# A change to a kernel

A Trainium2 kernel in raw Bass. Each change is traced through the code before it is run; then its result is given, and at the end why.

## The inputs

From the reference program:

~~~python
D_MODEL = 1024
BATCH = 1
SEQ = 512
DEPTH = 1
PLE_DIM = 256
EPS = 1e-6
NEG = -1e30
GDN_HEADS = 4
GDN_DK = 128
GDN_DV = 128
GDN_CONV = 4
GDN_CHUNK = 64
NSA_HEADS = 8
NSA_GROUPS = 2
NSA_HPG = NSA_HEADS // NSA_GROUPS
NSA_DK = 64
NSA_DV = 64
CMP_LEN = 32
CMP_STRIDE = 16
CMP_HIDDEN = 256
SEL_BLOCK = 64
SEL_TOPN = 16
SEL_QCHUNK = 64
WINDOW = 512
WIN_QBLOCK = 128
FORCED_SCORE = 1e9
D_FF = 2816
FFN_CONV = 3
IN_SPLITS = (
    GDN_HEADS * GDN_DK,
    GDN_HEADS * GDN_DK,
    GDN_HEADS * GDN_DV,
    GDN_HEADS * GDN_DV,
    GDN_HEADS,
    GDN_HEADS,
    NSA_HEADS * NSA_DK,
    NSA_GROUPS * NSA_DK,
    NSA_GROUPS * NSA_DV,
    NSA_GROUPS * NSA_DK,
    NSA_GROUPS * NSA_DV,
    NSA_GROUPS * NSA_DK,
    NSA_GROUPS * NSA_DV,
    NSA_HEADS * 3,
    2 * D_MODEL,
)
D_IN = sum(IN_SPLITS)
ATTN_HEADS = 8
HEAD_DIM = 64
ATTN_WIDTH = ATTN_HEADS * HEAD_DIM
CONV_GROUPS = 8
CONV_CH = D_MODEL - ATTN_WIDTH
MIX_WIDTH = ATTN_WIDTH + CONV_CH
CONV_KERNEL = 31
def setup_inputs(seed=0):
    out = dict(first_inputs(seed))
    for name, value in second_inputs(seed + 1).items():
        if name != "x":
            out[name + "_2"] = value
    return out
def setup_inputs(seed=0):
    import zlib
    import numpy as np
    out = dict(_drawn_inputs(seed))
    spreads = {}
    factors = {'cmp_pos_k': 8.0,
     'conv_ffn_b': 3.507,
     'mix_norm_g_2': 8.0,
     'conv_b_2': 17.282,
     'conv_ln_g_2': 29.021,
     'conv_ln_b_2': 29.453,
     'ffn_norm_g_2': 6.796,
     'final_norm_g_2': 21.391,
     'rel_bias_2': 2.708}
    for name, (base, spread) in spreads.items():
        noise = np.random.default_rng([zlib.crc32(name.encode()), seed]).standard_normal(out[name].shape)
        drawn = base * np.exp(spread * noise) if base else spread * noise
        out[name] = __import__('jax').numpy.asarray(drawn.astype(out[name].dtype))
    for name, factor in factors.items():
        out[name] = (out[name] * factor).astype(out[name].dtype)
    return out
~~~

## The kernel

This version passes the check below. Parts that the changes do not touch are left out, as marked.

~~~python
from contextlib import ExitStack
import numpy as np
import concourse.bass as bass
from concourse import mybir
F32 = mybir.dt.float32
F32R = mybir.dt.float32r
BF16 = mybir.dt.bfloat16
ALU = mybir.AluOpType
ACT = mybir.ActivationFunctionType
AX = mybir.AxisListType.X
P = 128
D = 1024
S = 512
DC = D // P
T = S // P
EPS = 1e-6
LN_EPS = 1e-5
NEG = -1e30
GH = 4
C = 64
NH, NG, DK = 8, 2, 64
R = NH // NG
CMP_LEN, CMP_STRIDE, CMP_HID = 32, 16, 256
NC = S // CMP_STRIDE - 1
# ... lines 25 to 27 left out
CT = 31
CC = 512 // P
# ... lines 30 to 37 left out
PIECE0, SEG0, NB, NSEG, NPIECE, NEXT = {}, {}, {}, {}, {}, {}
# ... lines 39 to 50 left out
RING0, _n = {}, 0
for _name, _, _, _ in PHASES:
    if _name in RING:
        RING0[_name] = _n
# ... lines 55 to 70 left out
def build(nc, wstream, xT, pT, cols_d, ident_d, causal_d, consts_d, cneg_d, c01_d, alibi_d, krow_d, crow_d,
          wsm_d, w1k_d, w1v_d, w2_d, bias2_d, out):
    with ExitStack() as ctx:
        def sb(name, shape, dt=F32, scope=ctx):
            return scope.enter_context(nc.sbuf_tensor(name, shape, dt))
        def sem(name):
            return ctx.enter_context(nc.semaphore(name))
        hT = sb("hT", [P, DC, S])
        AH = sb("AH", [P, DC, S], F32R)
        AL = sb("AL", [P, DC, S], F32R)
# ... lines 81 to 84 left out
        ones = sb("ones", [P, P])
        ident = sb("ident", [P, P])
        RR = sb("RR", [P, S])
        SQ = sb("SQ", [P, 2, S])
# ... lines 89 to 92 left out
        def col(name, j=0, n=1):
            if isinstance(j, int):
                return cols[:, COLS[name] + j:COLS[name] + j + n]
            return cols[:, bass.ds(j + COLS[name], n)]
# ... lines 97 to 105 left out
        with ExitStack() as x:
# ... lines 107 to 110 left out
            OFF = sb("OFF", [P, T, GH, P], F32, x)
            QK = sb("QK", [P, T, GH, P], F32, x)
            ST = sb("ST", [P, 2, GH, P], F32, x)
# ... lines 114 to 121 left out
            EX = sb("EX", [P, 4, T, GH], F32, x)
            GC = sb("GC", [P, T, GH], F32, x)
            BG = sb("BG", [P, T, GH], F32, x)
            RO = sb("RO", [P, T, GH], F32, x)
# ... lines 126 to 130 left out
        with ExitStack() as x:
            QT = sb("QT", [P, NH, S], F32, x)
            KT = sb("KT", [P, 2, NG, S], F32, x)
            V1 = sb("V1", [P, T, 2 * P], F32, x)
            KC = sb("KC", [P, NG, 32], F32, x)
            VB = sb("VB", [P, NG, R * DK], F32, x)
            W2 = sb("W2", [P, 4, DK], F32, x)
            SC = sb("SC", [P, T, NH, 32], F32, x)
# ... lines 139 to 150 left out
            Y = sb("Y", [P, T, NH * DK], F32, x)
# ... lines 152 to 166 left out
        with ExitStack() as x:
            MB2 = sb("MB2", [P, P], F32, x)
            QT2 = sb("QT2", [P, 4, S], F32, x)
            KT2 = sb("KT2", [P, 4, S], F32, x)
            V2 = sb("V2", [P, T, 512], F32, x)
            BT = sb("BT", [P, NH, 256], F32, x)
            PR2 = sb("PR2", [P, 4, S], F32, x)
            PT2 = sb("PT2", [P, 4, S], F32, x)
            Y2 = sb("Y2", [P, T, 512], F32, x)
            UG = sb("UG", [P, CC, S + CT - 1], F32, x)
            CU = sb("CU", [P, CC, S], F32, x)
# ... lines 178 to 183 stand in the diff
        seg_done = sem("seg_done")
        bank_free = sem("bank_free")
        N_CON, N_NSA = 3, 6
        x_landed, cols_landed, con_landed = [sem(f"x{q}_landed") for q in range(4)], sem("cols_landed"), sem("con_landed")
        ident_landed = sem("ident_landed")
        nsa_landed, w1_landed, p_landed, blk2_landed = (sem("nsa_landed"), sem("w1_landed"),
                                                         sem("p_landed"), sem("blk2_landed"))
        set_up, ws_split = sem("set_up"), sem("ws_split")
        rc_ready, rows_ps = sem("rc_ready"), sem("rows_ps")
        sq_ready, sq_used, ms_ready = sem("sq_ready"), sem("sq_used"), sem("ms_ready")
        rt_ready, rr_ready, h_ready, y0_saved = sem("rt_ready"), sem("rr_ready"), sem("h_ready"), sem("y0_saved")
# ... lines 195 to 201 stand in the diff
            def mark(self, ins):
                ins.then_inc(self.sem, 1)
                self.n += 1
            def wait(self, back=0):
                self.eng.wait_ge(self.sem, self.n - back)
            def link(self, ins):
                self.mark(ins)
                self.wait()
        def staged(ph, last):
            return NB[ph] if not last else (NB[NEXT[ph]] if NEXT[ph] else None)
        def pairs(eng, ph, body, first=0):
            n = NPIECE[ph] // 2
            if n - first > 2:
                with eng.Fori(first, n - 1) as i:
                    body(i, False)
            else:
                for i in range(first, n - 1):
                    body(i, False)
            body(n - 1, True)
        def stage_hi(act, ph, i, b, last):
            if staged(ph, last) is None:
                return
            n = staged(ph, last) * P
            act.wait_ge(raw_landed[b], 16 * (PIECE0[ph] // 2 + 2) + i * 16)
            act.wait_ge(seg_done, SEG0[ph] + NSEG[ph] * (b + 1) + i * (2 * NSEG[ph]))
            nc.scalar.activation(WH[b][:, 0:n], RAW[b][:, 0:n], ACT.Copy).then_inc(w_hi_done, 1)
        def stage_lo(dve, ph, i, b, last):
            if staged(ph, last) is None:
                return
            n = staged(ph, last) * P
            dve.wait_ge(w_hi_done, PIECE0[ph] + b + 3 + i * 2)
            nc.vector.tensor_tensor(WL[b][:, 0:n], RAW[b][:, 0:n], WH[b][:, 0:n].bitcast(F32),
                                    ALU.subtract).then_inc(w_lo_done, 1)
        def weights_ready(pe, ph, i, b):
            pe.wait_ge(w_lo_done, PIECE0[ph] + b + 1 + i * 2)
        def product(out_, b, j0, n, xh, xl, start=True, stop=True, ready=None):
            for k in range(n):
                if ready:
                    ready(k)
                w = slice((j0 + k) * P, (j0 + k + 1) * P)
                nc.tensor.matmul(out_, WH[b][:, w], xh[:, k, :], start=start and k == 0, stop=False)
                nc.tensor.matmul(out_, WH[b][:, w], xl[:, k, :], start=False, stop=False)
                last = nc.tensor.matmul(out_, WL[b][:, w], xh[:, k, :], start=False,
                                        stop=stop and k == n - 1)
            return last
        def turned(out_, x, eye):
            return nc.tensor.transpose(out_, x, eye)
# ... lines 249 to 255 left out
        def column_sums(sq, first, last):
            for t in range(T):
                ins = nc.tensor.matmul(ps[:, 7, t:t + 1], sq[:, t * P:(t + 1) * P], ones[:, 0:1],
# ... lines 259 to 304 left out
        def y_bank(m):
            return ps[:, m % 7, :]
# ... lines 307 to 332 left out
        def seg_ready(eng, ph, s, i=0, per=4):
            eng.wait_ge(seg_done, SEG0[ph] + s + 1 + i * per)
        def feature_major(pe, ph, xh, xl, new=None):
            def body(i, last):
                for b in range(2):
                    weights_ready(pe, ph, i, b)
                    for s in range(2):
                        c = 2 * b + s
                        bank_ready(pe, ph, c, i)
                        product(ps[:, ring(ph, c), :], b, 8 * s, DC, xh, xl).then_inc(seg_done, 1)
# ... lines 343 to 346 left out
            for k in range(DC):
                pe.wait_ge(in_lo, 8 * new + k + 1)
                for s in range(2):
                    ins = product(ps[:, ring(ph, s), :], 0, 8 * s + k, 1, xh[:, k:k + 1, :], xl[:, k:k + 1, :],
# ... lines 351 to 496 left out
        def bank_read(eng, ph, c, i=0):
            eng.wait_ge(bank_free, 4 + RING0[ph] + c + 1 + i * 4)
        def qkv_act(act):
            def body(i, last):
                for b in range(2):
                    for s in range(2):
                        c = 2 * b + s
                        seg_ready(act, "qkv", c, i)
                        nc.scalar.mul(flat(Tm[:, c, :, :]), ps[:, ring("qkv", c), :],
                                      col("cqkv", (c * 4 + 3) + i * 16)).then_inc(conv_base, 1)
                    for s in range(2):
                        c = 2 * b + s
                        bank_read(act, "qkv", c, i)
                        nc.scalar.activation(chunks(QKV, c, i), Tm[:, c:c + 1, :, :].rearrange("p c a b -> p c (a b)"),
                                             ACT.Silu).then_inc(silu_done, 1)
                    stage_hi(act, "qkv", i, b, last)
# ... lines 513 to 572 left out
        def qkv_dve(dve):
            def body(i, last):
                for b in range(2):
                    for s in range(2):
                        c = 2 * b + s
                        y = flat(Tm[:, c, :, :])
                        dve.wait_ge(conv_base, c + 1 + i * 4)
                        for j in range(1, 4):
                            if j > 1:
                                dve.wait_ge(conv_step, 2 * c + j - 1 + i * 8)
                            nc.vector.scalar_tensor_tensor(
                                y[:, j:S], ps[:, ring("qkv", c), 0:S - j], col("cqkv", (c * 4 + 3 - j) + i * 16),
                                y[:, j:S], ALU.mult, ALU.add).then_inc(conv_step if j < 3 else bank_free, 1)
                    stage_lo(dve, "qkv", i, b, last)
# ... lines 587 to 593 left out
        def gdn_dve(dve, own):
# ... lines 595 to 620 left out
            for t in range(T):
                o = 4 * (t % 2)
                dve.wait_ge(rows_done, t + 1)
                for h in range(GH):
                    ins = vec.scalar_tensor_tensor(Tm[:, t, h, :], ps[:, o, h * P:(h + 1) * P], GC[:, t, h:h + 1],
# ... lines 626 to 648 left out
            for t in range(T):
                tok = slice(t * P, (t + 1) * P)
# ... lines 651 to 656 left out
            for c in range(S // C):
# ... lines 658 to 664 left out
                for h in range(GH):
                    ins = vec.scalar_tensor_tensor(ST[:, (c + 1) % 2, h, :], ST[:, c % 2, h, :], EX[:, 2 + c % 2, t, h:h + 1],
# ... lines 667 to 669 left out
            for t in range(T):
                dve.wait_ge(o_sq, t + 1)
                ins = vec.tensor_reduce(RO[:, t, :], OFF[:, t, :, :], AX, ALU.add)
# ... lines 673 to 676 left out
            for t in range(T):
                vec.tensor_tensor(AT[:, t, :, :], AT[:, t, :, :], RO[:, t, :].unsqueeze(2).to_broadcast([P, GH, P]),
                                  ALU.mult).then_inc(on_ready, 1)
            bank_read(dve, "z", 3)
            for t in range(T):
                tok = slice(t * P, (t + 1) * P)
# ... lines 683 to 686 left out
                vec.scalar_tensor_tensor(tmp, ps[:, 4 + t % 2, :].rearrange("p (h n) -> p h n", h=GH), col("gdn"),
                                         ZS[:, :, tok], ALU.mult, ALU.mult).then_inc(yt_ready, 1)
                dve.wait_ge(yt_hi, t + 1)
                vec.tensor_tensor(YAL[:, :, tok], tmp, YAH[:, :, tok].bitcast(F32), ALU.subtract).then_inc(yt_lo, 1)
        def gdn_pool(pool):
# ... lines 692 to 695 left out
            for lev in range(1, 6):
                m = CS[:, CON["level"] + lev * P:CON["level"] + (lev + 1) * P].unsqueeze(1).to_broadcast([P, GH, P])
                for t in range(T):
                    pool.wait_ge(at_ready, T)
# ... lines 700 to 715 stand in the diff
            for b in range(2):
                weights_ready(pe, "ncmp", 0, b)
                bank_ready(pe, "ncmp", b)
                product(ps[:, ring("ncmp", b), :], b, 0, DC, AH, AL).then_inc(seg_done, 1)
            weights_ready(pe, "nk", 0, 0)
            for s in range(2):
                bank_ready(pe, "nk", s)
                product(ps[:, ring("nk", s), :], 0, 8 * s, DC, AH, AL).then_inc(seg_done, 1)
        def nv_pe(pe, c):
            pe.wait_ge(w_lo_done, PIECE0["nv"] + 1)
            bank_ready(pe, "nv", c)
            for t in (2 * c, 2 * c + 1):
                tok = slice(t * P, (t + 1) * P)
                o = ps[:, ring("nv", c), (t % 2) * 256:(t % 2) * 256 + 256]
                for k in range(DC):
                    w = slice(k * 256, (k + 1) * 256)
                    nc.tensor.matmul(o, AH[:, k, tok], WH[1][:, w], start=k == 0, stop=False)
                    nc.tensor.matmul(o, AL[:, k, tok], WH[1][:, w], start=False, stop=False)
                    last = nc.tensor.matmul(o, AH[:, k, tok], WL[1][:, w], start=False, stop=k == DC - 1)
            last.then_inc(seg_done, 1)
# ... lines 736 to 741 left out
        def nsa_proj_dve(dve):
            for m in range(4):
                seg_ready(dve, "nq", m)
                for s in range(2):
                    ins = nc.vector.tensor_scalar(QT[0:DK, 2 * m + s, :], ps[s * DK:(s + 1) * DK, ring("nq", m), :],
# ... lines 747 to 751 left out
            for x in range(2):
                dve.wait_ge(seg_done, SEG0["ncmp"] + x + 1)
                pos = cols[:, COLS["posk" if x == 0 else "posv"]:][:, 0:16]
                for g in range(NG):
                    src = ps[g * DK:(g + 1) * DK, ring("ncmp", x), :].rearrange("p (n k j) -> p j k n", k=8, j=2)
                    for par in range(2):
                        half = slice(par * DK, (par + 1) * DK)
                        for late in range(2):
                            ins = nc.vector.tensor_tensor(
# ... lines 761 to 765 left out
            for x in range(2):
                seg_ready(dve, "nk", x)
                for g in range(NG):
                    ins = nc.vector.tensor_copy(KT[0:DK, x, g, :], ps[g * DK:(g + 1) * DK, ring("nk", x), :])
# ... lines 770 to 903 left out
        def nsa_dve(dve, own):
# ... lines 905 to 972 left out
            for qt in range(T):
                tok = slice(qt * P, (qt + 1) * P)
# ... lines 975 to 977 left out
        def mix_pe(pe):
            pe.wait_ge(yb_lo, T)
            pe.wait_ge(yt_lo, T)
            def body(i, last):
                for b in range(2):
                    weights_ready(pe, "mix", i, b)
                    y_h, y_l = (YAH, YAL) if b == 0 else (YBH, YBL)
                    bank_ready(pe, "mix", 2 * b, i)
                    product(ps[:, ring("mix", 2 * b), :], b, 0, DC, AH, AL).then_inc(seg_done, 1)
                    bank_ready(pe, "mix", 2 * b + 1, i)
                    product(ps[:, ring("mix", 2 * b + 1), :], b, DC, 4, y_h, y_l).then_inc(seg_done, 1)
# ... lines 989 to 991 left out
        def mix_act(act):
            def body(i, last):
                for b in range(2):
                    seg_ready(act, "mix", 2 * b, i)
                    nc.scalar.activation(SQ[:, b, :], ps[:, ring("mix", 2 * b), :], ACT.Tanh, scale=0.5).then_inc(gate_ready, 1)
                    stage_hi(act, "mix", i, b, last)
                act.wait_ge(mix_sum, i + 1)
                nc.scalar.activation(at(GHI, i), TMP[:, 0:1, :], ACT.Copy, scale=0.5).then_inc(mix_hi, 1)
            pairs(act, "mix", body)
        def mix_dve(dve):
            def body(i, last):
# ... lines 1003 to 1048 left out
        def up_pe(pe, ph, j):
            pe.wait_ge(in_lo, 8 * j + 1)
            def body(i, last):
                for b in range(2):
                    weights_ready(pe, ph, i, b)
                    for s in range(2):
                        bank_ready(pe, ph, 2 * b + s, i)
                        product(ps[:, ring(ph, 2 * b + s), :], b, 8 * s, DC, AH, AL).then_inc(seg_done, 1)
# ... lines 1057 to 1059 left out
        def up_act(act):
            def body(i, last):
                for b in range(2):
                    for s, buf in enumerate((CG, CV)):
                        seg_ready(act, "up", 2 * b + s, i)
                        nc.scalar.activation(buf[:, b, :], ps[:, ring("up", 2 * b + s), :], ACT.Identity,
                                             bias=col("cffnb", (2 * b + s) + i * 4),
                                             scale=col("cffn", (6 * b + 3 * s + 2) + i * 12)).then_inc(up_base, 1)
                    stage_hi(act, "up", i, b, last)
                    bank_read(act, "up", 2 * b, i)
                    nc.scalar.activation(CG[:, b, :], CG[:, b, :], ACT.Gelu_apprx_tanh).then_inc(up_gelu, 1)
                    act.wait_ge(up_prod, b + 1 + i * 2)
                    nc.scalar.activation(at(HH, i * 2 + b), CG[:, b:b + 1, :], ACT.Copy).then_inc(hid_hi, 1)
            pairs(act, "up", body)
        def up_dve(dve):
            def body(i, last):
# ... lines 1076 to 1093 left out
        def up2_act(act):
            def body(i, last):
                for b in range(2):
                    seg_ready(act, "up2", 2 * b, i)
                    nc.scalar.activation(CG[:, b, :], ps[:, ring("up2", 2 * b), :], ACT.Silu).then_inc(up_gelu, 1)
                    stage_hi(act, "up2", i, b, last)
                    bank_read(act, "up2", 2 * b + 1, i)
                    nc.scalar.activation(at(HH, i * 2 + b), CG[:, b:b + 1, :], ACT.Copy).then_inc(hid_hi, 1)
            pairs(act, "up2", body)
        def up2_dve(dve):
            def body(i, last):
                for b in range(2):
                    dve.wait_ge(up_gelu, FC + b + 1 + i * 2)
                    seg_ready(dve, "up2", 2 * b + 1, i)
                    nc.vector.tensor_tensor(CG[:, b, :], CG[:, b, :], ps[:, ring("up2", 2 * b + 1), :],
                                            ALU.mult).then_inc(bank_free, 2)
                    stage_lo(dve, "up2", i, b, last)
                    dve.wait_ge(hid_hi, FC + b + 1 + i * 2)
                    nc.vector.tensor_tensor(at(HL, i * 2 + b), CG[:, b:b + 1, :], at(HH, i * 2 + b).bitcast(F32),
                                            ALU.subtract).then_inc(hid_lo, 1)
# ... lines 1114 to 1120 left out
        def down_seg(eng, ph, m):
            eng.wait_ge(seg_done, m * 2 + (SEG0[ph] + 2))
        def down_act(act):
            def chunk(m, par, last):
                stage_hi(act, "down", m, 0, last)
                down_seg(act, "down", m)
                square_in(act, 3, m, par, ps[:, 0:1, :] if last else at(ps, m))
                stage_hi(act, "down", m, 1, last)
            down_chunks(act, chunk)
        def down_dve(dve):
            def chunk(m, par, last):
                stage_lo(dve, "down", m, 0, last)
                if isinstance(m, int) and m == 0:
                    dve.wait_ge(sq_ready, 8 * 3 + 1)
                    nc.vector.tensor_copy(YX[:, :], ps[:, 0, :]).then_inc(y0_saved, 1)
                stage_lo(dve, "down", m, 1, last)
# ... lines 1137 to 1144 stand in the diff
                b, i = m % 2, m // 2
                weights_ready(pe, "ple", i, b)
                bank_ready(pe, "ple", 2 * b, i)
                if m == 0:
                    pe.wait_ge(h_ready, 8 + max(ring("ple", 0), ring("ple", 1)) + 1)
                product(ps[:, ring("ple", 2 * b), :], b, 0, 2, PH, PL).then_inc(seg_done, 1)
                bank_ready(pe, "ple", 2 * b + 1, i)
                product(ps[:, ring("ple", 2 * b + 1), :], b, 2, DC, AH, AL,
                        ready=(lambda k: pe.wait_ge(in_lo, 8 * 2 + k + 1)) if m == 0 else None).then_inc(seg_done, 1)
            add_gathered(pe, 4)
        def ple_act(act):
            act.wait_ge(p_landed, 16)
            nc.scalar.activation(PH[:, :, :], PX[:, :, :], ACT.Copy).then_inc(ph_ready, 1)
            for m in range(DC):
                act.wait_ge(h_ready, 8 + m + 1)
                nc.scalar.activation(AH[:, m, :], hT[:, m, :], ACT.Copy).then_inc(in_hi, 1)
            for m in range(DC):
                b, i = m % 2, m // 2
                seg_ready(act, "ple", 2 * b + 1, i)
                if m >= 2:
                    bank_read(act, "ple", 2 * b + 1, i - 1)
                nc.scalar.activation(GP[:, b, :], ps[:, ring("ple", 2 * b + 1), :], ACT.Tanh, scale=0.5).then_inc(e_gate, 1)
                stage_hi(act, "ple", i, b, m >= 6)
                act.wait_ge(bank_free, 4 + RING0["ple"] + 2 * m + 2)
                square_in(act, 4, m, b, E[:, m:m + 1, :])
        def ple_input(dve):
            for m in range(DC + 1):
                if m < DC:
                    post_chunk(dve, 1, m, "ffn_post", YX[:, :] if m == 0 else y_bank(m))
                if m == 1:
                    dve.wait_ge(ph_ready, 1)
                    nc.vector.tensor_tensor(PL[:, :, :], PX[:, :, :], PH[:, :, :].bitcast(F32), ALU.subtract).then_inc(pl_ready, 1)
                if m >= 1:
                    dve.wait_ge(in_hi, 8 * 2 + m)
                    nc.vector.tensor_tensor(AL[:, m - 1, :], hT[:, m - 1, :], AH[:, m - 1, :].bitcast(F32),
                                            ALU.subtract).then_inc(in_lo, 1)
        def ple_dve(dve):
            for m in range(DC):
                b, i = m % 2, m // 2
                dve.wait_ge(e_gate, m + 1)
                nc.vector.tensor_scalar(GP[:, b, :], GP[:, b, :], 0.5, 0.5, ALU.mult, ALU.add).then_inc(e_half, 1)
                dve.wait_ge(e_half, m + 1)
                nc.vector.tensor_tensor(E[:, m, :], GP[:, b, :], ps[:, ring("ple", 2 * b), :], ALU.mult).then_inc(bank_free, 2)
# ... lines 1188 to 1202 stand in the diff
            for b in range(2):
                weights_ready(pe, "v2", 0, b)
                for t in range(T):
                    tok = slice(t * P, (t + 1) * P)
                    if b == 0:
                        bank_ready(pe, "v2", t)
                    for k in range(4):
                        w = slice(k * 512, (k + 1) * 512)
                        o, kk = ps[:, ring("v2", t), :], 4 * b + k
                        nc.tensor.matmul(o, AH[:, kk, tok], WH[b][:, w], start=kk == 0, stop=False)
                        nc.tensor.matmul(o, AL[:, kk, tok], WH[b][:, w], start=False, stop=False)
                        last = nc.tensor.matmul(o, AH[:, kk, tok], WL[b][:, w], start=False, stop=kk == DC - 1)
                    if t % 2:
                        last.then_inc(seg_done, 1)
# ... lines 1217 to 1224 stand in the diff
                pe.wait_ge(p2_ready, u + 1)
                if u >= 2:
                    pe.wait_ge(pt2_sb, u - 1)
                for kt in range(qt + 1):
                    last = turned(ps[:, 4 + u % 2, kt * P:(kt + 1) * P], PR2[:, u % 4, kt * P:(kt + 1) * P], ident[:, :])
                last.then_inc(pt2_ps, 1)
            def values(u):
                qt, h = UNITS2[u]
                pe.wait_ge(pt2_sb, u + 1)
                if u >= 4 and h % 2 == 0:
                    pe.wait_ge(o3_done, u // 2 - 1)
                for kt in range(qt + 1):
# ... lines 1237 to 1242 stand in the diff
            for u in range(n + 1):
                if u + 2 < n:
                    scores(u + 2)
                if u < n:
# ... lines 1247 to 1269 stand in the diff
                    pe.wait_ge(h_ready, 25)
                product(y_bank(m), m // 2 % 2, 8 * (m % 2), DC, AH, AL).then_inc(seg_done, 1)
            add_gathered(pe, 6)
        def blk2_act(act):
            for c in range(CC):
                i, b = c // 2, c % 2
                seg_ready(act, "glu", 2 * b + 1, i)
                if c >= 2:
# ... lines 1278 to 1287 stand in the diff
                n = (UNITS2[u][0] + 1) * P
                act.wait_ge(pt2_ps, u + 1)
                if u >= 4:
                    act.wait_ge(o3_ps, u - 3)
                nc.scalar.copy(PT2[:, u % 4, 0:n], ps[:, 4 + u % 2, 0:n]).then_inc(pt2_sb, 1)
            for u, (qt, h) in enumerate(UNITS2):
                n, pair = (qt + 1) * P, u // 2
                act.wait_ge(s2_max, u + 1)
                if u >= 4:
# ... lines 1297 to 1318 stand in the diff
                act.wait_ge(cu_ready, c + 1)
                nc.scalar.activation(AH[:, 4 + c, :], CU[:, c, :], ACT.Copy).then_inc(cu_hi, 1)
            for m in range(DC):
                act.wait_ge(h_ready, 25 + m)
                square_in(act, 6, m, m % 2, hT[:, m:m + 1, :])
                if m % 2:
# ... lines 1325 to 1330 stand in the diff
                dve.wait_ge(glu_gate, c + 1)
# ... lines 1332 to 1337 stand in the diff
            def taps(n):
# ... lines 1339 to 1347 stand in the diff
            for p in range(NPIECE["qk2"]):
                i, b = p // 2, p % 2
                for s in range(2):
                    c = 2 * b + s
                    seg_ready(dve, "qk2", c, i)
                    if i == 0:
                        ins = vec.tensor_scalar(QT2[:, c, :], ps[:, ring("qk2", c), :], DK ** -0.5, None, ALU.mult)
# ... lines 1355 to 1380 stand in the diff
                dve.wait_ge(o3_ps, 2 * pair + 2)
                own.link(vec.reciprocal(RL2[:, b, :], LS2[:, pair % 4, :]))
                y = Y2[:, qt, h * DK:(h + 2) * DK].rearrange("p (x d) -> p x d", x=2)
                vec.tensor_tensor(y, ps[:, 6 + b, 0:2 * DK].rearrange("p (x d) -> p x d", x=2),
                                  RL2[:, b, :].unsqueeze(2).to_broadcast([P, 2, DK]), ALU.mult).then_inc(o3_done, 1)
            n = len(UNITS2)
            top(0)
            top(1)
            for u in range(n + 1):
                if u + 2 < n:
# ... lines 1391 to 1412 stand in the diff
            for m in range(DC):
                seg_ready(dve, "wo2", m)
                vec.tensor_tensor(hT[:, m, :], hT[:, m, :], y_bank(m), ALU.add).then_inc(h_ready, 1)
                if m >= 2:
                    gather(dve, 6, m - 1, (m - 1) % 2)
# ... lines 1418 to 1423 stand in the diff
                act.wait_ge(h_ready, m + 33)
                square_in(act, 7, m, par, at(hT, m))
                stage_hi(act, "down2", m, 1, last)
            down_chunks(act, chunk)
        def down2_dve(dve):
            def chunk(m, par, last):
                stage_lo(dve, "down2", m, 0, last)
                down_seg(dve, "down2", m)
                nc.vector.tensor_tensor(at(hT, m), at(hT, m), ps[:, 0:1, :] if last else at(ps, m), ALU.add).then_inc(h_ready, 1)
                stage_lo(dve, "down2", m, 1, last)
# ... lines 1434 to 1436 left out
        def out_dve(dve):
            for m in range(DC):
                if m >= 2:
                    dve.wait_ge(out_stored[m % 2], 16 * (m // 2))
                nc.vector.scalar_tensor_tensor(TMP[:, m % 2, :], hT[:, m, :], col("final", m), RR[:, :], ALU.mult,
# ... lines 1442 to 1445 left out
        def first_lo(dve, b):
            dve.wait_ge(w_hi_done, b + 1)
            nc.vector.tensor_tensor(WL[b][:, :], RAW[b][:, :], WH[b][:, :].bitcast(F32), ALU.subtract).then_inc(w_lo_done, 1)
# ... lines 1449 to 1484 left out
        def _(pool):
            pool.memset(ones[:, :], 1.0).then_inc(set_up, 1)
            gdn_pool(pool)
            pool.wait_ge(yt_lo, T)
            nc.gpsimd.tensor_copy(MB[:, 0, :], ident[:, :]).then_inc(mb_ready, 1)
# ... lines 1490 to 1496 left out
            pool.dma_start(W1[0][:, :, :], w1k_d).then_inc(w1_landed, 16)
            pool.dma_start(W1[1][:, :, :], w1v_d).then_inc(w1_landed, 16)
            pool.wait_ge(seg_done, SEG0["ple"])
            pool.dma_start(PX[:, :, :], pT.rearrange("(c p) s -> p c s", p=P)).then_inc(p_landed, 16)
# ... lines 1501 to 1506 stand in the diff
            act.dma_start(ident[:, :], ident_d).then_inc(ident_landed, 16)
            for dst, src in ((NG_T[:, :], causal_d), (CS[:, :], consts_d), (WSR[:, :], wsm_d)):
                act.dma_start(dst, src).then_inc(con_landed, 16)
            for m in range(DC):
# ... lines 1511 to 1547 left out
        def _(dve):
            own = Own(dve, dve_own)
# ... lines 1550 to 1616 left out
def shape_tables():
# ... lines 1618 to 1625 left out
    ident = np.eye(P, dtype=np.float32)
# ... lines 1627 to 1675 left out
    consts, ident, causal, cneg, c01, alibi, krow, crow = shape_tables()
# ... lines 1677 to 1679 left out
    vec = lambda x: x.reshape(-1, P).T
# ... lines 1681 to 1698 left out
    bias = a["rel_bias_2"][t5_bucket(np.maximum(q + P - kk, 0))].transpose(0, 2, 1)
# ... lines 1700 to 1718 left out
~~~

## The check

Each version is built for the chip and then run in the instruction-level simulator with its race detector on. The run must end, and the outputs must be finite and agree with the reference within bounds. A version can fail by a data race, a semaphore race, a deadlock, NaN or inf, wrong values, a read of memory that it has not written, or a refusal by the build. The simulator fills memory that was never written with NaN and refuses most reads of bytes that still belong to an earlier tile.

## Change 1, to the kernel above

~~~diff
--- before.py
+++ after.py
@@ -178,6 +178,8 @@
             NM2 = sb("NM2", [P, 4, 1], F32, x)
             LS2 = sb("LS2", [P, 4, 2], F32, x)
             RL2 = sb("RL2", [P, 2, 2], F32, x)
+            B2 = sb("B2", [P, CC], F32, x)
+            VC = sb("VC", [P, T], F32, x)
         ps = ctx.enter_context(nc.psum_tensor("ps", [P, 8, 512], F32))
         raw_landed = [sem(f"raw{b}_landed") for b in range(2)]
         w_hi_done, w_lo_done = sem("w_hi_done"), sem("w_lo_done")
@@ -195,7 +197,7 @@
         in_tmp, in_hi, in_lo = sem("in_tmp"), sem("in_hi"), sem("in_lo")
         out_ready, out_stored = sem("out_ready"), [sem(f"out_stored{b}") for b in range(2)]
         post_tmp = sem("post_tmp")
-        dve_own, act_own, pool_own = sem("dve_own"), sem("act_own"), sem("pool_own")
+        dve_own = sem("dve_own")
         class Own:
             def __init__(self, eng, sem_):
                 self.eng, self.sem, self.n = eng, sem_, 0
@@ -700,16 +702,16 @@
                     if lev > 1:
                         pool.wait_ge(y_ps, 4 * (lev - 1) + t + 1)
                     nc.gpsimd.tensor_tensor(OFF[:, t, :, :], AT[:, t, :, :], m, ALU.mult).then_inc(off_ready, 1)
-        comp_ready, z_ready, hid_ps, hid_ready, kv_c_ps, kv_c_sb = (sem(n) for n in (
-            "comp_ready", "z_ready", "hid_ps", "hid_ready", "kv_c_ps", "kv_c_sb"))
+        hid_ps, hid_ready, kv_c_ps, kv_c_sb = (sem(n) for n in (
+            "hid_ps", "hid_ready", "kv_c_ps", "kv_c_sb"))
         cs_ps, cs_max, cs_exp, cs_pr, cp_ps, cp_sb, co_ps, co_done = (sem(n) for n in (
             "cs_ps", "cs_max", "cs_exp", "cs_pr", "cp_ps", "cp_sb", "co_ps", "co_done"))
         s_ps, s_max, p_ready, pt_ps, o2_ps, o2_done = (sem(n) for n in (
             "s_ps", "s_max", "p_ready", "pt_ps", "o2_ps", "o2_done"))
         pt_sb = [sem(f"pt_sb{b}") for b in range(2)]
         yb_ps, yb_hi, yb_lo, mb_ready = (sem(n) for n in ("yb_ps", "yb_hi", "yb_lo", "mb_ready"))
-        gate_ready, mix_sum, mix_hi, mix_lo, mix_ab = (sem(n) for n in (
-            "gate_ready", "mix_sum", "mix_hi", "mix_lo", "mix_ab"))
+        gate_ready, mix_sum, mix_hi, mix_lo = (sem(n) for n in (
+            "gate_ready", "mix_sum", "mix_hi", "mix_lo"))
         UNITS = [(qt, h, x) for qt in reversed(range(T)) for h in range(NH) for x in range(2)]
         def nsa_proj_pe(pe):
             feature_major(pe, "nq", AH, AL)
@@ -1137,8 +1139,8 @@
                 if not isinstance(m, int) or m:
                     gather(dve, 3, m, par)
             down_chunks(dve, chunk)
-        ph_ready, pl_ready, e_gate, e_half, e_ready = (sem(n) for n in (
-            "ph_ready", "pl_ready", "e_gate", "e_half", "e_ready"))
+        ph_ready, pl_ready, e_gate, e_half = (sem(n) for n in (
+            "ph_ready", "pl_ready", "e_gate", "e_half"))
         def ple_pe(pe):
             pe.wait_ge(pl_ready, 1)
             for m in range(DC):
@@ -1188,15 +1190,22 @@
                 stage_lo(dve, "ple", i, b, m >= 6)
                 if m:
                     gather(dve, 4, m, b)
-        glu_gate, u_done, bt_ready, b_added, s2_ps, s2_max, p2_ready = (sem(n) for n in (
-            "glu_gate", "u_done", "bt_ready", "b_added", "s2_ps", "s2_max", "p2_ready"))
+        glu_gate, b_added, s2_ps, s2_max, p2_ready = (sem(n) for n in (
+            "glu_gate", "b_added", "s2_ps", "s2_max", "p2_ready"))
         pt2_ps, pt2_sb, o3_ps, o3_done, y2_ps, y2_hi, y2_lo = (sem(n) for n in (
             "pt2_ps", "pt2_sb", "o3_ps", "o3_done", "y2_ps", "y2_hi", "y2_lo"))
-        taps_begun, tap_done, conv_biased, mu_ps, centred, csq_ready, var_ps, var_ready, var_root, normed, cu_ready, cu_hi, cu_lo = (
-            sem(n) for n in ("taps_begun", "tap_done", "conv_biased", "mu_ps", "centred", "csq_ready", "var_ps", "var_ready",
-                             "var_root", "normed", "cu_ready", "cu_hi", "cu_lo"))
+        prod_ready = sem("prod_ready")
+        taps_begun, tap_done, last_tap_done, mu_ps, mu_ready, centred, csq_ready = (sem(n) for n in (
+            "taps_begun", "tap_done", "last_tap_done", "mu_ps", "mu_ready", "centred", "csq_ready"))
+        var_ps, var_ready, var_root, var_rec, var_rows, normed, cu_ready, cu_hi, cu_lo = (sem(n) for n in (
+            "var_ps", "var_ready", "var_root", "var_rec", "var_rows", "normed", "cu_ready", "cu_hi", "cu_lo"))
         UNITS2 = [(qt, h) for qt in reversed(range(T)) for h in range(NH)]
-        TAPS = [(j, c) for j in range(CT) for c in range(CC)]
+        DVE_CC = CC // 2
+        TAPS = [(j, c) for j in range(CT) for c in range(DVE_CC)]
+        LATE_TAPS = [(j, c) for j in range(CT) for c in range(DVE_CC, CC)]
+        U_MEAN, U_SQUARE, U_VAR, U_ROWS = 3, 9, 12, 16
+        def y2_bank(qt):
+            return (0, 1, 2, 4)[qt]
         def blk2_pe(pe):
             feature_major(pe, "glu", AH, AL, new=3)
             feature_major(pe, "qk2", AH, AL)
@@ -1217,8 +1226,11 @@
             def scores(u):
                 qt, h = UNITS2[u]
                 n, r = (qt + 1) * P, slice((h % 2) * DK, (h % 2 + 1) * DK)
-                pe.wait_ge(p2_ready, u - 3) if u >= 4 else pe.wait_ge(bank_free, 4 + RING0["up2"])
-                nc.tensor.matmul(ps[:, u % 4, 0:n], QT2[r, h // 2, qt * P:n], KT2[r, h // 2, 0:n], start=True,
+                if u >= 3:
+                    pe.wait_ge(p2_ready, u - 2)
+                else:
+                    bank_read(pe, "v2", (u - RING0["v2"]) % 4)
+                nc.tensor.matmul(ps[:, u % 3, 0:n], QT2[r, h // 2, qt * P:n], KT2[r, h // 2, 0:n], start=True,
                                  stop=True).then_inc(s2_ps, 1)
             def turn(u):
                 qt, h = UNITS2[u]
@@ -1237,6 +1249,19 @@
                     last = nc.tensor.matmul(ps[:, 6 + u // 2 % 2, (h % 2) * DK:(h % 2 + 1) * DK], PT2[:, u % 4, kt * P:(kt + 1) * P],
                                             V2[:, kt, h * DK:(h + 1) * DK], start=kt == 0, stop=kt == qt)
                 last.then_inc(o3_ps, 1)
+            def norm_mean():
+                pe.wait_ge(tap_done, len(TAPS))
+                pe.wait_ge(last_tap_done, len(LATE_TAPS))
+                for c in range(CC):
+                    last = nc.tensor.matmul(ps[:, 3, :], ones[:, :], CU[:, c, :], start=c == 0, stop=c == CC - 1)
+                last.then_inc(mu_ps, 1)
+            def norm_var():
+                pe.wait_ge(csq_ready, 1)
+                for c in range(CC):
+                    for t in range(T):
+                        last = nc.tensor.matmul(ps[:, 3, t:t + 1], UG[:, c, t * P:(t + 1) * P], ones[:, 0:1],
+                                                start=c == 0 and t == 0, stop=c == CC - 1 and t == T - 1)
+                last.then_inc(var_ps, 1)
             n = len(UNITS2)
             scores(0)
             scores(1)
@@ -1247,23 +1272,32 @@
                     turn(u)
                 if u:
                     values(u - 1)
+                if u == U_MEAN:
+                    norm_mean()
+                if u == U_VAR:
+                    norm_var()
+                if u == U_ROWS:
+                    pe.wait_ge(var_rec, 1)
+                    for t in range(T):
+                        last = nc.tensor.matmul(ps[:, 3, t * P:(t + 1) * P], VC[:, t:t + 1].to_broadcast([P, P]),
+                                                ident[:, :], start=True, stop=True)
+                    last.then_inc(var_rows, 1)
             pe.wait_ge(o3_done, n // 2)
             for qt in range(T):
                 for c in range(4):
-                    last = turned(ps[:, qt, c * P:(c + 1) * P], Y2[:, qt, c * P:(c + 1) * P], ident[:, :])
+                    last = turned(ps[:, y2_bank(qt), c * P:(c + 1) * P], Y2[:, qt, c * P:(c + 1) * P], ident[:, :])
                 last.then_inc(y2_ps, 1)
-            pe.wait_ge(conv_biased, CC)
-            for c in range(CC):
-                last = nc.tensor.matmul(ps[:, 4, :], ones[:, :], CU[:, c, :], start=c == 0, stop=c == CC - 1)
-            last.then_inc(mu_ps, 1)
-            pe.wait_ge(csq_ready, 1)
-            for c in range(CC):
-                last = nc.tensor.matmul(ps[:, 5, :], ones[:, :], PT2[:, c, :],
-                                        start=c == 0, stop=c == CC - 1)
-            last.then_inc(var_ps, 1)
             pe.wait_ge(y2_lo, T)
-            pe.wait_ge(cu_lo, CC)
-            for m in range(DC):
+            weights_ready(pe, "wo2", 0, 0)
+            for k in range(DC):
+                if k >= 4:
+                    pe.wait_ge(cu_lo, k - 3)
+                for m in range(2):
+                    ins = product(y_bank(m), 0, 8 * m + k, 1, AH[:, k:k + 1, :], AL[:, k:k + 1, :], start=k == 0,
+                                  stop=k == DC - 1)
+                    if k == DC - 1:
+                        ins.then_inc(seg_done, 1)
+            for m in range(2, DC):
                 if m % 2 == 0:
                     weights_ready(pe, "wo2", m // 4, m // 2 % 2)
                 if m == 7:
@@ -1278,10 +1312,23 @@
                     act.wait_ge(bank_free, 4 + RING0["glu"] + 2 * c - 2)
                 nc.scalar.activation(SQ[:, b, :], ps[:, ring("glu", 2 * b + 1), :], ACT.Tanh, scale=0.5).then_inc(glu_gate, 1)
                 stage_hi(act, "glu", i, b, i == 1)
-            def body(i, last):
-                for b in range(2):
-                    stage_hi(act, "qk2", i, b, last)
-            pairs(act, "qk2", body)
+            act.wait_ge(taps_begun, 1)
+            bank_read(act, "glu", 7)
+            left = list(enumerate(LATE_TAPS))
+            def products(n):
+                for k, (j, c) in left[:n]:
+                    src, w = UG[:, c, j:j + S], col("cw2", c * CT + j)
+                    if j == 0:
+                        ins = nc.scalar.activation(CU[:, c, :], src, ACT.Identity, bias=B2[:, c:c + 1], scale=w)
+                    else:
+                        act.wait_ge(last_tap_done, k - 1)
+                        ins = nc.scalar.mul(SQ[:, k % 2, :], src, w)
+                    ins.then_inc(prod_ready, 1)
+                del left[:n]
+            for p in range(NPIECE["qk2"]):
+                products(7)
+                stage_hi(act, "qk2", p // 2, p % 2, p >= 2)
+            products(len(LATE_TAPS))
             for b in range(2):
                 stage_hi(act, "v2", 0, b, True)
             def save(u):
@@ -1297,22 +1344,21 @@
                     act.wait_ge(pt2_ps, u - 3)
                 if pair >= 4 and h % 2 == 0:
                     act.wait_ge(o3_done, pair - 3)
-                nc.scalar.activation(PR2[:, u % 4, 0:n], ps[:, u % 4, 0:n], ACT.Exp, bias=NM2[:, u % 4, :],
+                nc.scalar.activation(PR2[:, u % 4, 0:n], ps[:, u % 3, 0:n], ACT.Exp, bias=NM2[:, u % 4, :],
                                      accum_out=LS2[:, pair % 4, h % 2:h % 2 + 1]).then_inc(p2_ready, 1)
                 if u:
                     save(u - 1)
+                if u == U_SQUARE:
+                    act.wait_ge(centred, CC)
+                    nc.scalar.activation(UG[:, :, 0:S], CU[:, :, :], ACT.Square).then_inc(csq_ready, 1)
+                if u == U_VAR + 2:
+                    act.wait_ge(var_ready, 1)
+                    nc.scalar.activation(VC[:, :], VC[:, :], ACT.Sqrt).then_inc(var_root, 1)
             save(len(UNITS2) - 1)
             for qt in range(T):
                 act.wait_ge(y2_ps, qt + 1)
-                nc.scalar.activation(AH[:, 0:4, qt * P:(qt + 1) * P], ps[:, qt, :].rearrange("p (c n) -> p c n", c=4),
+                nc.scalar.activation(AH[:, 0:4, qt * P:(qt + 1) * P], ps[:, y2_bank(qt), :].rearrange("p (c n) -> p c n", c=4),
                                      ACT.Copy).then_inc(y2_hi, 1)
-            act.wait_ge(tap_done, len(TAPS))
-            for c in range(CC):
-                nc.scalar.activation(CU[:, c, :], CU[:, c, :], ACT.Identity, bias=col("cb2", c), scale=0.5).then_inc(conv_biased, 1)
-            act.wait_ge(centred, 1)
-            nc.scalar.activation(PT2[:, :, :], CU[:, :, :], ACT.Square).then_inc(csq_ready, 1)
-            act.wait_ge(var_ready, 1)
-            nc.scalar.activation(RR[:, :], RR[:, :], ACT.Sqrt).then_inc(var_root, 1)
             for c in range(CC):
                 act.wait_ge(normed, c + 1)
                 nc.scalar.activation(CU[:, c, :], CU[:, c, :], ACT.Silu, bias=col("lnb", c), scale=col("lng", c)).then_inc(cu_ready, 1)
@@ -1325,6 +1371,7 @@
                     stage_hi(act, "wo2", m // 4, m // 2 % 2, m >= 4)
         def blk2_dve(dve, own):
             vec = nc.vector
+            own.mark(vec.tensor_scalar(B2[:, :], col("cb2", 0, CC), 2.0, None, ALU.mult))
             vec.memset(UG[:, :, 0:CT - 1], 0.0).then_inc(taps_begun, 1)
             for c in range(CC):
                 i, b = c // 2, c % 2
@@ -1332,6 +1379,7 @@
                 vec.scalar_tensor_tensor(UG[:, c, CT - 1:], SQ[:, b, :], 1.0, ps[:, ring("glu", 2 * b), :], ALU.add,
                                          ALU.mult).then_inc(bank_free, 2)
                 stage_lo(dve, "glu", i, b, i == 1)
+            own.wait()
             dve.wait_ge(taps_begun, 1)
             bank_read(dve, "glu", 7)
             left = list(enumerate(TAPS))
@@ -1339,9 +1387,9 @@
                 for k, (j, c) in left[:n]:
                     src, w = UG[:, c, j:j + S], col("cw2", c * CT + j)
                     if j == 0:
-                        ins = vec.tensor_scalar(CU[:, c, :], src, w, None, ALU.mult)
+                        ins = vec.tensor_scalar(CU[:, c, :], src, w, B2[:, c:c + 1], ALU.mult, ALU.add)
                     else:
-                        dve.wait_ge(tap_done, k - CC + 1)
+                        dve.wait_ge(tap_done, k - DVE_CC + 1)
                         ins = vec.scalar_tensor_tensor(CU[:, c, :], src, w, CU[:, c, :], ALU.mult, ALU.add)
                     ins.then_inc(tap_done, 1)
                 del left[:n]
@@ -1355,26 +1403,24 @@
                     else:
                         ins = vec.tensor_copy(KT2[:, c, :], ps[:, ring("qk2", c), :])
                     ins.then_inc(bank_free, 1)
-                    taps(3)
+                    taps(4)
                 stage_lo(dve, "qk2", i, b, i == 1)
-                taps(4)
+                taps(5)
             dve.wait_ge(blk2_landed, 32)
             own.link(vec.tensor_tensor(BT[:, :, :], BT[:, :, :], col("far", 0, 8).unsqueeze(2).to_broadcast([P, NH, 256]), ALU.subtract))
             own.link(vec.tensor_tensor(BT[:, :, P:], BT[:, :, P:], MB2[:, :].unsqueeze(1).to_broadcast([P, NH, P]), ALU.add))
-            taps(12)
-            dve.wait_ge(seg_done, SEG0["wo2"])
-            for t in range(T):
+            taps(len(TAPS))
+            for t in range(T):
+                if t % 2 == 0:
+                    seg_ready(dve, "v2", 2 + t // 2)
                 vec.tensor_copy(V2[:, t, :], ps[:, ring("v2", t), :]).then_inc(bank_free, 1)
-                if t % 2:
-                    stage_lo(dve, "v2", 0, t // 2, True)
-            bank_read(dve, "v2", 3)
             def top(u):
                 qt, h = UNITS2[u]
                 n, w = (qt + 1) * P, min((qt + 1) * P, 256)
                 dve.wait_ge(s2_ps, u + 1)
-                vec.tensor_tensor(ps[:, u % 4, n - w:n], ps[:, u % 4, n - w:n], BT[:, h, 256 - w:256], ALU.add).then_inc(b_added, 1)
+                vec.tensor_tensor(ps[:, u % 3, n - w:n], ps[:, u % 3, n - w:n], BT[:, h, 256 - w:256], ALU.add).then_inc(b_added, 1)
                 dve.wait_ge(b_added, u + 1)
-                vec.tensor_reduce(NM2[:, u % 4, :], ps[:, u % 4, 0:n], AX, ALU.max, negate=True).then_inc(s2_max, 1)
+                vec.tensor_reduce(NM2[:, u % 4, :], ps[:, u % 3, 0:n], AX, ALU.max, negate=True).then_inc(s2_max, 1)
             def add(pair):
                 qt, h = UNITS2[2 * pair]
                 b = pair % 2
@@ -1391,22 +1437,26 @@
                     top(u + 2)
                 if u and u % 2 == 0:
                     add(u // 2 - 1)
-                taps(2)
-            taps(len(TAPS))
+                if u == U_MEAN + 1:
+                    dve.wait_ge(mu_ps, 1)
+                    vec.tensor_scalar(RR[:, :], ps[:, 3, :], 1.0 / 512, None, ALU.mult).then_inc(mu_ready, 1)
+                if u == U_VAR + 1:
+                    dve.wait_ge(var_ps, 1)
+                    vec.tensor_scalar(VC[:, :], ps[:, 3, 0:T], 1.0 / 512, 4 * LN_EPS, ALU.mult, ALU.add).then_inc(var_ready, 1)
+                if u == U_ROWS - 1:
+                    dve.wait_ge(var_root, 1)
+                    vec.reciprocal(VC[:, :], VC[:, :]).then_inc(var_rec, 1)
+                if U_ROWS < u <= U_ROWS + CC:
+                    c = u - U_ROWS - 1
+                    dve.wait_ge(var_rows, 1)
+                    vec.tensor_tensor(CU[:, c, :], CU[:, c, :], ps[:, 3, :], ALU.mult).then_inc(normed, 1)
+                if u in (U_ROWS + 6, U_ROWS + 8):
+                    stage_lo(dve, "v2", 0, (u - U_ROWS - 6) // 2, True)
             for qt in range(T):
                 tok = slice(qt * P, (qt + 1) * P)
                 dve.wait_ge(y2_hi, qt + 1)
-                vec.tensor_tensor(AL[:, 0:4, tok], ps[:, qt, :].rearrange("p (c n) -> p c n", c=4),
+                vec.tensor_tensor(AL[:, 0:4, tok], ps[:, y2_bank(qt), :].rearrange("p (c n) -> p c n", c=4),
                                   AH[:, 0:4, tok].bitcast(F32), ALU.subtract).then_inc(y2_lo, 1)
-            dve.wait_ge(mu_ps, 1)
-            own.link(vec.tensor_scalar(RR[:, :], ps[:, 4, :], 1.0 / 512, None, ALU.mult))
-            vec.tensor_tensor(CU[:, :, :], CU[:, :, :], RR[:, :].unsqueeze(1).to_broadcast([P, CC, S]), ALU.subtract).then_inc(centred, 1)
-            dve.wait_ge(var_ps, 1)
-            vec.tensor_scalar(RR[:, :], ps[:, 5, :], 1.0 / 512, LN_EPS, ALU.mult, ALU.add).then_inc(var_ready, 1)
-            dve.wait_ge(var_root, 1)
-            own.link(vec.reciprocal(RR[:, :], RR[:, :]))
-            for c in range(CC):
-                vec.tensor_tensor(CU[:, c, :], CU[:, c, :], RR[:, :], ALU.mult).then_inc(normed, 1)
             for c in range(CC):
                 dve.wait_ge(cu_hi, c + 1)
                 vec.tensor_tensor(AL[:, 4 + c, :], CU[:, c, :], AH[:, 4 + c, :].bitcast(F32), ALU.subtract).then_inc(cu_lo, 1)
@@ -1418,6 +1468,17 @@
                 if m % 2:
                     stage_lo(dve, "wo2", m // 4, m // 2 % 2, m >= 4)
             gather(dve, 6, DC - 1, 1)
+        def conv_pool(pool):
+            for k, (j, c) in enumerate(LATE_TAPS):
+                pool.wait_ge(prod_ready, k + 1)
+                if j:
+                    pool.wait_ge(last_tap_done, k - 1)
+                    nc.gpsimd.tensor_tensor(CU[:, c, :], CU[:, c, :], SQ[:, k % 2, :], ALU.add).then_inc(last_tap_done, 1)
+                else:
+                    nc.gpsimd.memset(B2[:, c:c + 1], 0.0).then_inc(last_tap_done, 1)
+            pool.wait_ge(mu_ready, 1)
+            for c in range(CC):
+                nc.gpsimd.tensor_tensor(CU[:, c, :], CU[:, c, :], RR[:, :], ALU.subtract).then_inc(centred, 1)
         def down2_act(act):
             def chunk(m, par, last):
                 stage_hi(act, "down2", m, 0, last)
@@ -1501,6 +1562,7 @@
             pool.wait_ge(h_ready, 24)
             pool.dma_start(BT[:, :, :], bias2_d).then_inc(blk2_landed, 16)
             pool.dma_start(MB2[:, :], causal_d).then_inc(blk2_landed, 16)
+            conv_pool(pool)
         @block.scalar
         def _(act):
             act.dma_start(cols[:, :], cols_d).then_inc(cols_landed, 16)
~~~

### Trace

**Step 1, the hunks in order.**
- B2 [P,4] and VC [P,4] are added to the third scope.
- `act_own`, `pool_own` and six other semaphore names go; `conv_biased` goes; `prod_ready`, `last_tap_done`, `mu_ready`, `var_rec` and `var_rows` come.
- TAPS shrinks to c=0,1 (62 taps). LATE_TAPS covers c=2,3 (62) on ACT and Pool.
- `scores`, `top` and the Exp use bank u % 3. Bank 3 serves the conv norm.
- `norm_mean`, `norm_var` and a row broadcast enter the PE loop at u=3, 12, 16.
- Y2 transposes go to banks 0, 1, 2, 4. The first two wo2 outputs are interleaved by k.
- ACT gets `products`, Square into UG, and Sqrt on VC.
- DVE gets B2, V2 copies with finer waits, the norm pieces, and a later `stage_lo` for v2.
- Pool gets `conv_pool`.

**Step 2, names and space.** Does a printed line still use a removed name? The uses of `conv_biased` leave with it, and the visible Own is `Own(dve, dve_own)`. Left-out lines cannot be checked. The semaphore count falls by four. B2 and VC add 16 bytes each per partition before padding; no total can be formed.

**Step 3, scaling.** Formerly CU became 0.5·conv + cb2. Now the j=0 tap adds B2 = 2·cb2, so CU is exactly twice as large. The variance is four times as large, and `4 * LN_EPS` matches. `1.0 / 512` covers 4 chunks of 128. The normalized values agree.

**Step 4, B2.** DVE marks the B2 write, and `own.wait()` precedes its taps. ACT reads B2[:,2:4] after `bank_read(act, "glu", 7)`, met by DVE's last glu instruction, queued behind the B2 write. The Trainium skill's PSUM page states strict FIFO for the VectorE queue, and increments fire on completion. The printed GDN loops likewise keep only the last `ins` of several. That wait also covers all of UG and the gate's reads of SQ.

**Step 5, late taps.** k=0: ACT writes CU[:,2], `prod_ready` 1; Pool clears B2[:,2], whose reader has finished, `last_tap_done` 1. k=2: ACT waits `last_tap_done` ≥ 1 and writes SQ slot 0; Pool waits `prod_ready` 3 and `last_tap_done` 1, then adds to CU[:,2]. k=30: ACT waits 29, so taps 0..28 are done, and slot 0's last reader was k=28. Pool's wait for 29 covers the previous write of the same channel, k=28. k=61: 60, slot 1, previous user 59. Each semaphore has one incrementing engine. The GPSIMD page's warning about Pool instructions without a wait is met, since every dependent add waits.

DVE taps: `k - DVE_CC + 1` = k-1, again covering k-2. Four pieces take 13 each, 52, and `taps(len(TAPS))` issues the last 10.

**Step 6, can ACT's products block staging?** Pool reaches `conv_pool` after h_ready 24 and after issuing both the BT and MB2 transfers, so DVE's `blk2_landed` does not depend on it. ACT issues 28 products amid the four qk2 stages and 34 later; Pool needs only ACT for them. Stage arguments p//2, p%2, p>=2 equal the former static pair loop. No cycle.

**Step 7, V2 and scores.** v2 increments seg_done on odd t, four times in all. `seg_ready(dve, "v2", 2 + t // 2)` waits for the third before t=0,1 and the fourth before t=2,3, which is when their b=1 sums end.

For scores(0..2), `(u - RING0["v2"]) % 4` finds the c whose bank is u if the ring is (RING0 + c) % 4. The `ring` body is left out; `i * 4` in `bank_read` with a bank fixed across i fits four banks. The copy of that bank must then have finished, and the DVE writes of QT2 and KT2 precede it. For u=3, p2_ready ≥ 1 means Exp(0) has read bank 0; u=31 waits 29, Exp(28), bank 1. NM2 has four slots and is reused behind a stronger wait than before.

**Step 8, bank 3 and the loop order.** PE u=3: values(2) needs pt2_sb, hence s2_max, hence DVE past all V2 copies, so bank 3 is free. norm_mean waits for both tap counts, 62 each. DVE u=4: top(6) needs scores(6) from PE u=4, after norm_mean; mu_ps is then met. RR is written and Pool subtracts per c, after PE has read CU.

ACT u=9: `centred` 4 comes from Pool without anything later. Square overwrites UG, whose tap readers all precede mu_ps. PE u=12: csq_ready implies DVE has read the mean. norm_var clears bank 3's bits only at c=0,t=0; columns 1..3 then overwrite on clear bits and accumulate afterwards, as the PSUM page describes.

DVE u=13: top(15) needs scores(15), at PE u=13, which needs p2_ready 13. ACT u=14 takes its Exp and save(13) before waiting var_ready. DVE u=14: add(6) needs o3_ps 14, from values(13), whose save(13) is before that wait. DVE u=15: scores(17) needs p2_ready 15, Exp(14), already done. Then reciprocal, var_rec, and PE u=16. DVE u=17..20 multiply CU from bank 3. No wait points back at its own waiter.

**Step 9, the row broadcast.** The stationary operand is VC[:,t] repeated over 128 columns and the moving operand is ident, so out[m,n] = VC[n,t]. Each t has start and stop in its own 128 columns; a later start clears bits and keeps data. The zero-step free dimension leaves dim 0 as the partitions. The old contents were read before var_ready.

**Step 10, the tail.** `o3_done` 16 frees banks 0, 1, 2 and 4: the last Exp and save reads precede the last values. wo2 m=0,1 use weight columns 8m+k of buffer 0, the former layout, in separate banks after y2_lo 4. k=4 waits cu_lo 1, k=7 waits 4; cu_lo follows cu_hi. Bank 3 next serves m=3, after y2_lo, which DVE raises after its multiplies. m=2 asks for buffer 1, as before. The v2 `stage_lo` at u=22 and 24 precedes any wo2 wait, and w_hi_done already implies v2's matmuls finished. RR's next write on DVE follows Pool's reads through centred, csq_ready and var_ps.

**Step 11, weighing.** No fault has survived. The riskiest access is Square's overwrite of UG while three engines have used it as tap input; `act.wait_ge(centred, CC)` closes it, through mu_ps and both tap counts. What remains is in left-out lines: the `ring` body, hidden uses of the removed names. The forecast is a pass.

Verdict before the run: it passes the check (chance of passing: 87 in 100).

### Result

The version passed the check.

## Why change 1 passed

A near version was refused by the build:

~~~text
ValueError: I-478: Engine Pool is invalid for TensorScalarPtr instruction. Must be DVE. A scalar_tensor_tensor runs only on the Vector engine (DVE), and the compiler refuses the program. Use nc.vector.scalar_tensor_tensor
  line 1769, in kernel: build(nc, **args)
  line 1536, in build: @block.gpsimd
  line 1556, in _: conv_pool(pool)
  line 1468, in conv_pool: ins = nc.gpsimd.scalar_tensor_tensor(CU[:, c, :], src, w, CU[:, c, :], ALU.mult, ALU.add)
~~~

From that version to this one (the hunks that bear on the fault; 5 others are left out):

~~~diff
--- before.py
+++ after.py
@@ -1195,4 +1195,5 @@
         pt2_ps, pt2_sb, o3_ps, o3_done, y2_ps, y2_hi, y2_lo = (sem(n) for n in (
             "pt2_ps", "pt2_sb", "o3_ps", "o3_done", "y2_ps", "y2_hi", "y2_lo"))
+        prod_ready = sem("prod_ready")
         taps_begun, tap_done, last_tap_done, mu_ps, mu_ready, centred, csq_ready = (sem(n) for n in (
             "taps_begun", "tap_done", "last_tap_done", "mu_ps", "mu_ready", "centred", "csq_ready"))
@@ -1200,7 +1201,8 @@
             "var_ps", "var_ready", "var_root", "var_rec", "var_rows", "normed", "cu_ready", "cu_hi", "cu_lo"))
         UNITS2 = [(qt, h) for qt in reversed(range(T)) for h in range(NH)]
-        DVE_CC = CC - 1
+        DVE_CC = CC // 2
         TAPS = [(j, c) for j in range(CT) for c in range(DVE_CC)]
-        U_MEAN, U_SQUARE, U_VAR = 22, 27, 30
+        LATE_TAPS = [(j, c) for j in range(CT) for c in range(DVE_CC, CC)]
+        U_MEAN, U_SQUARE, U_VAR, U_ROWS = 3, 9, 12, 16
         def y2_bank(qt):
             return (0, 1, 2, 4)[qt]
@@ -1252,5 +1252,5 @@
             def norm_mean():
                 pe.wait_ge(tap_done, len(TAPS))
-                pe.wait_ge(last_tap_done, CT)
+                pe.wait_ge(last_tap_done, len(LATE_TAPS))
                 for c in range(CC):
                     last = nc.tensor.matmul(ps[:, 3, :], ones[:, :], CU[:, c, :], start=c == 0, stop=c == CC - 1)
@@ -1312,8 +1313,21 @@
                 nc.scalar.activation(SQ[:, b, :], ps[:, ring("glu", 2 * b + 1), :], ACT.Tanh, scale=0.5).then_inc(glu_gate, 1)
                 stage_hi(act, "glu", i, b, i == 1)
-            def body(i, last):
-                for b in range(2):
-                    stage_hi(act, "qk2", i, b, last)
-            pairs(act, "qk2", body)
+            act.wait_ge(taps_begun, 1)
+            bank_read(act, "glu", 7)
+            left = list(enumerate(LATE_TAPS))
+            def products(n):
+                for k, (j, c) in left[:n]:
+                    src, w = UG[:, c, j:j + S], col("cw2", c * CT + j)
+                    if j == 0:
+                        ins = nc.scalar.activation(CU[:, c, :], src, ACT.Identity, bias=B2[:, c:c + 1], scale=w)
+                    else:
+                        act.wait_ge(last_tap_done, k - 1)
+                        ins = nc.scalar.mul(SQ[:, k % 2, :], src, w)
+                    ins.then_inc(prod_ready, 1)
+                del left[:n]
+            for p in range(NPIECE["qk2"]):
+                products(7)
+                stage_hi(act, "qk2", p // 2, p % 2, p >= 2)
+            products(len(LATE_TAPS))
             for b in range(2):
                 stage_hi(act, "v2", 0, b, True)
@@ -1457,15 +1470,11 @@
             gather(dve, 6, DC - 1, 1)
         def conv_pool(pool):
-            c = CC - 1
-            pool.wait_ge(taps_begun, 1)
-            bank_read(pool, "glu", 7)
-            for j in range(CT):
-                src, w = UG[:, c, j:j + S], col("cw2", c * CT + j)
-                if j == 0:
-                    ins = nc.gpsimd.tensor_scalar(CU[:, c, :], src, w, B2[:, c:c + 1], ALU.mult, ALU.add)
+            for k, (j, c) in enumerate(LATE_TAPS):
+                pool.wait_ge(prod_ready, k + 1)
+                if j:
+                    pool.wait_ge(last_tap_done, k - 1)
+                    nc.gpsimd.tensor_tensor(CU[:, c, :], CU[:, c, :], SQ[:, k % 2, :], ALU.add).then_inc(last_tap_done, 1)
                 else:
-                    pool.wait_ge(last_tap_done, j)
-                    ins = nc.gpsimd.scalar_tensor_tensor(CU[:, c, :], src, w, CU[:, c, :], ALU.mult, ALU.add)
-                ins.then_inc(last_tap_done, 1)
+                    nc.gpsimd.memset(B2[:, c:c + 1], 0.0).then_inc(last_tap_done, 1)
             pool.wait_ge(mu_ready, 1)
             for c in range(CC):
~~~

The change splits the depthwise convolution so that Pool adds half of the channels. It could most easily have broken on what Pool is asked to execute. The fused tap `CU = src * w + CU` with a per-partition weight is a `scalar_tensor_tensor`. The near version wrote `ins = nc.gpsimd.scalar_tensor_tensor(CU[:, c, :], src, w, CU[:, c, :], ALU.mult, ALU.add)`, and the build answered that Engine Pool is invalid for TensorScalarPtr and "Must be DVE". That rule comes from the message.

This version splits the tap. ACT forms the product with `nc.scalar.mul(SQ[:, k % 2, :], src, w)`. For every tap after j=0, Pool then runs only `nc.gpsimd.tensor_tensor(CU[:, c, :], CU[:, c, :], SQ[:, k % 2, :], ALU.add)`, whose operands are all in SBUF. The GPSIMD page treats `tensor_tensor` add as an ordinary Pool operation.

The split creates a two-slot handoff. `pool.wait_ge(prod_ready, k + 1)` orders each product before its add. `act.wait_ge(last_tap_done, k - 1)` keeps ACT from overwriting a slot until add k-2 has finished. Pool's own wait on `last_tap_done` orders the adds into one channel. The near run stopped at the build, so its other lines were not run.

On a chip. No chip run of this version is shown, and a pass in the simulator leaves that open.

The trace in hindsight. The forecast was right. Step 5 decided the handoff: 62 late taps, k=30 waits 29, k=61 waits 60, all recounted and correct.

One clause is false: step 11 says that three engines have used UG as tap input, but in this version only DVE and ACT read UG for taps, while Pool reads SQ and CU. Its conclusion stands, since both tap counts precede mu_ps. The larger gap is that no step asked whether Pool accepts the instructions given to it, the risk the near version hit; step 11 called Square's overwrite of UG the riskiest access instead. Step 4 leaned on FIFO order and on other loops for the B2 write reaching ACT; the Vector page warns that the drain is no data-visibility fence. The pass settles that only for the checker.

Step 2 on removed names and step 7 on the `ring` body rested on left-out lines; the pass settles both doubts for this build and run.

To carry over. When elementwise work moves from Vector to Pool, check that Pool accepts each instruction form: here `scalar_tensor_tensor` was refused and plain `tensor_tensor` was accepted. If the operation is split over two engines, recount the waits on the shared slots in both directions.
